# Staging depth of the down-projection activations, x2 reload schedule, and order of the vector engine's split work around the output projection

A Trainium2 kernel in raw Bass, reviewed for correctness before it was run.

## The reference

~~~python
import jax, jax.numpy as jnp
from jax import lax
import numpy as np
D_MODEL = 1024
BATCH = 1
SEQ = 1024
DEPTH = 1
DEC_BATCH = 8
DEC_SEQ = 1
PAST_LEN = 1024
PAGE_SIZE = 128
HEAD_DIM = 64
N_HEADS = 8
N_KV_HEADS = 2
GQA_GROUP = N_HEADS // N_KV_HEADS
WINDOW = 128
D_ATTN = N_HEADS * HEAD_DIM
D_KV = N_KV_HEADS * HEAD_DIM
D_LRU = 256
N_LRU_BLOCKS = 4
LRU_BLOCK = D_LRU // N_LRU_BLOCKS
LRU_CONV = 4
LRU_C = 8.0
D_SC = 256
SC_CONV = 3
D_MIX = D_ATTN + D_LRU + D_SC
D_IN = D_ATTN + 2 * D_KV + 2 * D_LRU + 3 * D_SC
D_FF = 2816
FFN_CONV = 3
EPS = 1e-6
kernel_name = "hymba_style_swa_rglru_shortconv_decoder_step"
def rmsnorm(x, g):
    xf = x.astype(jnp.float32)
    y = xf * lax.rsqrt(jnp.mean(xf * xf, axis=-1, keepdims=True) + EPS)
    return (y * g.astype(jnp.float32)).astype(x.dtype)
def causal_conv(buf, u, w):
    T = u.shape[1]
    K = w.shape[0]
    xp = jnp.concatenate([buf, u], axis=1)
    y = xp[:, 0:T] * w[0]
    for k in range(1, K):
        y = y + xp[:, k:k + T] * w[k]
    return y, xp[:, T:]
def sink_softmax(s, sink):
    m = jnp.maximum(jnp.max(s, axis=-1, keepdims=True), sink)
    p = jnp.exp(s - m)
    return p / (jnp.sum(p, axis=-1, keepdims=True) + jnp.exp(sink - m))
def attn_prompt(q, k, v, sinks):
    B, T, _ = q.shape
    nb = T // WINDOW
    qb = q.reshape(B, nb, WINDOW, N_KV_HEADS, GQA_GROUP, HEAD_DIM)
    kb = k.reshape(B, nb, WINDOW, N_KV_HEADS, HEAD_DIM)
    vb = v.reshape(B, nb, WINDOW, N_KV_HEADS, HEAD_DIM)
    pad = ((0, 0), (1, 0), (0, 0), (0, 0), (0, 0))
    kk = jnp.concatenate([jnp.pad(kb, pad)[:, :-1], kb], axis=2)
    vv = jnp.concatenate([jnp.pad(vb, pad)[:, :-1], vb], axis=2)
    s = jnp.einsum('bnqkgd,bnskd->bnkgqs', qb, kk).astype(jnp.float32) * (HEAD_DIM ** -0.5)
    qi = jnp.arange(WINDOW)[:, None] + WINDOW
    kj = jnp.arange(2 * WINDOW)[None, :]
    diff = qi - kj
    band = (diff >= 0) & (diff <= WINDOW)
    first = (jnp.arange(nb)[:, None, None] == 0) & (kj[None] < WINDOW)
    mask = band[None] & ~first
    s = jnp.where(mask[None, :, None, None], s, -jnp.inf)
    sink = sinks.reshape(N_KV_HEADS, GQA_GROUP)[:, :, None, None].astype(jnp.float32)
    p = sink_softmax(s, sink).astype(v.dtype)
    o = jnp.einsum('bnkgqs,bnskd->bnqkgd', p, vv).reshape(B, T, D_ATTN)
    k_new = k[:, -WINDOW:].reshape(B, WINDOW, N_KV_HEADS, HEAD_DIM)
    v_new = v[:, -WINDOW:].reshape(B, WINDOW, N_KV_HEADS, HEAD_DIM)
    return o, k_new, v_new
def attn_sample(q, k, v, cache_k, cache_v, sinks):
    B, T, _ = q.shape
    W = cache_k.shape[1]
    kk = jnp.concatenate([cache_k, k.reshape(B, T, N_KV_HEADS, HEAD_DIM)], axis=1)
    vv = jnp.concatenate([cache_v, v.reshape(B, T, N_KV_HEADS, HEAD_DIM)], axis=1)
    qg = q.reshape(B, T, N_KV_HEADS, GQA_GROUP, HEAD_DIM)
    s = jnp.einsum('btkgd,bskd->bkgts', qg, kk).astype(jnp.float32) * (HEAD_DIM ** -0.5)
    diff = (W + jnp.arange(T))[:, None] - jnp.arange(W + T)[None, :]
    mask = (diff >= 0) & (diff <= WINDOW)
    s = jnp.where(mask, s, -jnp.inf)
    sink = sinks.reshape(N_KV_HEADS, GQA_GROUP)[:, :, None, None].astype(jnp.float32)
    p = sink_softmax(s, sink).astype(v.dtype)
    o = jnp.einsum('bkgts,bskd->btkgd', p, vv).reshape(B, T, D_ATTN)
    return o, kk[:, -W:], vv[:, -W:]
def rglru(xc, h0, wa, ba, wi, bi, lam):
    B, T, _ = xc.shape
    xh = xc.reshape(B, T, N_LRU_BLOCKS, LRU_BLOCK)
    r = jax.nn.sigmoid(jnp.einsum('btnc,ncd->btnd', xh, wa).reshape(B, T, D_LRU) + ba)
    i = jax.nn.sigmoid(jnp.einsum('btnc,ncd->btnd', xh, wi).reshape(B, T, D_LRU) + bi)
    log_a = -LRU_C * r * jax.nn.softplus(-lam)
    a = jnp.exp(log_a)
    bx = jnp.sqrt(-jnp.expm1(2.0 * log_a)) * (i * xc)
    bx = bx.at[:, 0].add(a[:, 0] * h0)
    def combine(left, right):
        a1, b1 = left
        a2, b2 = right
        return a1 * a2, a2 * b1 + b2
    _, h = lax.associative_scan(combine, (a, bx), axis=1)
    return h, h[:, -1]
def decoder_layer(x, attn_cache, h0, lru_buf, sc_buf, ffn_buf,
                  g_mix, w_in, sinks, lru_conv_w, lru_conv_b, lru_wa, lru_ba, lru_wi, lru_bi,
                  lru_lambda, sc_conv_w, g_out, w_out, g_ffn, w_up, ffn_conv_w, w_down):
    h = rmsnorm(x, g_mix)
    z = h @ w_in
    cuts = np.cumsum([D_ATTN, D_KV, D_KV, D_LRU, D_LRU, D_SC, D_SC]).tolist()
    q, k, v, lru_x, lru_g, sc_b, sc_c, sc_u = jnp.split(z, cuts, axis=-1)
    if attn_cache is None:
        a_out, k_new, v_new = attn_prompt(q, k, v, sinks)
    else:
        a_out, k_new, v_new = attn_sample(q, k, v, attn_cache[0], attn_cache[1], sinks)
    xc, lru_buf_new = causal_conv(lru_buf, lru_x, lru_conv_w)
    hseq, h_last = rglru(xc + lru_conv_b, h0, lru_wa, lru_ba, lru_wi, lru_bi, lru_lambda)
    b_out = hseq * jax.nn.gelu(lru_g)
    sc_conv, sc_buf_new = causal_conv(sc_buf, sc_c * sc_u, sc_conv_w)
    c_out = sc_b * sc_conv
    merged = jnp.concatenate([
        rmsnorm(a_out, g_out[:D_ATTN]),
        rmsnorm(b_out, g_out[D_ATTN:D_ATTN + D_LRU]),
        rmsnorm(c_out, g_out[D_ATTN + D_LRU:])], axis=-1)
    x = x + merged @ w_out
    up = rmsnorm(x, g_ffn) @ w_up
    upc, ffn_buf_new = causal_conv(ffn_buf, up, ffn_conv_w)
    u, gt = jnp.split(upc, 2, axis=-1)
    x = x + (jax.nn.silu(gt) * u) @ w_down
    return x, (k_new, v_new, h_last, lru_buf_new, sc_buf_new, ffn_buf_new)
def setup_inputs(seed: int = 0) -> dict:
    key = jax.random.key(seed)
    ks = jax.random.split(key, 32)
    nrm = jax.random.normal
    f32 = jnp.float32
    win = min(WINDOW, PAST_LEN)
    u = jax.random.uniform(ks[20], (DEPTH, D_LRU), f32, 0.9, 0.999)
    s = u ** (1.0 / LRU_C)
    lam = jnp.log(s) - jnp.log1p(-s)
    return {
        "x_prompt": nrm(ks[0], (BATCH, SEQ, D_MODEL), f32),
        "x_sample": nrm(ks[1], (DEC_BATCH, DEC_SEQ, D_MODEL), f32),
        "cache_k": nrm(ks[2], (DEPTH, DEC_BATCH, win, N_KV_HEADS, HEAD_DIM), f32),
        "cache_v": nrm(ks[3], (DEPTH, DEC_BATCH, win, N_KV_HEADS, HEAD_DIM), f32),
        "state_rglru": 0.5 * nrm(ks[4], (DEPTH, DEC_BATCH, D_LRU), f32),
        "state_lru_conv": 0.5 * nrm(ks[5], (DEPTH, DEC_BATCH, LRU_CONV - 1, D_LRU), f32),
        "state_sconv": 0.5 * nrm(ks[6], (DEPTH, DEC_BATCH, SC_CONV - 1, D_SC), f32),
        "state_ffn_conv": 0.5 * nrm(ks[7], (DEPTH, DEC_BATCH, FFN_CONV - 1, 2 * D_FF), f32),
        "g_mix": 1.0 + 0.02 * nrm(ks[8], (DEPTH, D_MODEL), f32),
        "w_in": nrm(ks[9], (DEPTH, D_MODEL, D_IN), f32) * D_MODEL ** -0.5,
        "sinks": 0.5 * nrm(ks[10], (DEPTH, N_HEADS), f32),
        "lru_conv_w": nrm(ks[11], (DEPTH, LRU_CONV, D_LRU), f32) * LRU_CONV ** -0.5,
        "lru_conv_b": 0.01 * nrm(ks[12], (DEPTH, D_LRU), f32),
        "lru_wa": nrm(ks[13], (DEPTH, N_LRU_BLOCKS, LRU_BLOCK, LRU_BLOCK), f32) * LRU_BLOCK ** -0.5,
        "lru_ba": 0.01 * nrm(ks[14], (DEPTH, D_LRU), f32),
        "lru_wi": nrm(ks[15], (DEPTH, N_LRU_BLOCKS, LRU_BLOCK, LRU_BLOCK), f32) * LRU_BLOCK ** -0.5,
        "lru_bi": 0.01 * nrm(ks[16], (DEPTH, D_LRU), f32),
        "lru_lambda": lam,
        "sc_conv_w": nrm(ks[17], (DEPTH, SC_CONV, D_SC), f32) * SC_CONV ** -0.5,
        "g_out": 1.0 + 0.02 * nrm(ks[18], (DEPTH, D_MIX), f32),
        "w_out": nrm(ks[19], (DEPTH, D_MIX, D_MODEL), f32) * D_MIX ** -0.5,
        "g_ffn": 1.0 + 0.02 * nrm(ks[21], (DEPTH, D_MODEL), f32),
        "w_up": nrm(ks[22], (DEPTH, D_MODEL, 2 * D_FF), f32) * D_MODEL ** -0.5,
        "ffn_conv_w": nrm(ks[23], (DEPTH, FFN_CONV, 2 * D_FF), f32) * FFN_CONV ** -0.5,
        "w_down": nrm(ks[24], (DEPTH, D_FF, D_MODEL), f32) * D_FF ** -0.5,
        "g_final": 1.0 + 0.02 * nrm(ks[25], (D_MODEL,), f32),
    }
def _stack(states, i):
    return jnp.stack([s[i] for s in states])
def reference(x_prompt, x_sample, cache_k, cache_v, state_rglru, state_lru_conv, state_sconv,
              state_ffn_conv, g_mix, w_in, sinks, lru_conv_w, lru_conv_b, lru_wa, lru_ba,
              lru_wi, lru_bi, lru_lambda, sc_conv_w, g_out, w_out, g_ffn, w_up, ffn_conv_w,
              w_down, g_final):
    B = x_prompt.shape[0]
    dt = x_prompt.dtype
    h0_p = jnp.zeros((B, D_LRU), dt)
    lru_buf_p = jnp.zeros((B, LRU_CONV - 1, D_LRU), dt)
    sc_buf_p = jnp.zeros((B, SC_CONV - 1, D_SC), dt)
    ffn_buf_p = jnp.zeros((B, FFN_CONV - 1, 2 * D_FF), dt)
    xp, xs = x_prompt, x_sample
    p_states, s_states = [], []
    for l in range(DEPTH):
        lw = (g_mix[l], w_in[l], sinks[l], lru_conv_w[l], lru_conv_b[l], lru_wa[l], lru_ba[l],
              lru_wi[l], lru_bi[l], lru_lambda[l], sc_conv_w[l], g_out[l], w_out[l], g_ffn[l],
              w_up[l], ffn_conv_w[l], w_down[l])
        xp, sp = decoder_layer(xp, None, h0_p, lru_buf_p, sc_buf_p, ffn_buf_p, *lw)
        xs, ss = decoder_layer(xs, (cache_k[l], cache_v[l]), state_rglru[l], state_lru_conv[l],
                               state_sconv[l], state_ffn_conv[l], *lw)
        p_states.append(sp)
        s_states.append(ss)
    y_prompt = rmsnorm(xp, g_final)
    y_sample = rmsnorm(xs, g_final)
    new_cache_k_prompt = _stack(p_states, 0)
    new_cache_v_prompt = _stack(p_states, 1)
    new_state_rglru_prompt = _stack(p_states, 2)
    new_state_lru_conv_prompt = _stack(p_states, 3)
    new_state_sconv_prompt = _stack(p_states, 4)
    new_state_ffn_conv_prompt = _stack(p_states, 5)
    new_cache_k_sample = _stack(s_states, 0)
    new_cache_v_sample = _stack(s_states, 1)
    new_state_rglru_sample = _stack(s_states, 2)
    new_state_lru_conv_sample = _stack(s_states, 3)
    new_state_sconv_sample = _stack(s_states, 4)
    new_state_ffn_conv_sample = _stack(s_states, 5)
    return (y_prompt, y_sample,
            new_cache_k_prompt, new_cache_v_prompt, new_state_rglru_prompt,
            new_state_lru_conv_prompt, new_state_sconv_prompt, new_state_ffn_conv_prompt,
            new_cache_k_sample, new_cache_v_sample, new_state_rglru_sample,
            new_state_lru_conv_sample, new_state_sconv_sample, new_state_ffn_conv_sample)
_drawn_inputs = setup_inputs
def setup_inputs(seed=0):
    import zlib
    import numpy as np
    out = dict(_drawn_inputs(seed))
    spreads = {}
    factors = {'sinks': 8.0,
     'lru_ba': 8.0,
     'lru_bi': 8.0,
     'g_out': 29.919,
     'g_final': 21.907,
     'g_ffn': 7.19}
    for name, (base, spread) in spreads.items():
        noise = np.random.default_rng([zlib.crc32(name.encode()), seed]).standard_normal(out[name].shape)
        drawn = base * np.exp(spread * noise) if base else spread * noise
        out[name] = __import__('jax').numpy.asarray(drawn.astype(out[name].dtype))
    for name, factor in factors.items():
        out[name] = (out[name] * factor).astype(out[name].dtype)
    return out
~~~

## The kernel before

This version passed the check below.

Parts that the change does not touch are left out, as marked.

~~~python
from contextlib import ExitStack
import numpy as np
import concourse.bass as bass
from concourse import mybir
F32 = mybir.dt.float32
F32R = mybir.dt.float32r
ALU = mybir.AluOpType
ACT = mybir.ActivationFunctionType
P = 128
D = 1024
KD = D // P
SEQ = 1024
NS = 8
T = SEQ + NS
NT = 3
TW = T // NT
LAST = TW - NS
HD = 64
G = 2
HG = 4
WIN = 128
NB = SEQ // WIN
FF = 2816
NF = FF // P
NG = NF // 2
EPS = 1e-6
SCALE = HD ** -0.5
MASKED = -1e30
C_LRU = 8.0
RAW, SPLIT = 3, 2
Z_SLOTS = 16
OUT_SLOT0 = Z_SLOTS
OUT_SLOTS = 2 * KD
FFN_SLOT0 = OUT_SLOT0 + OUT_SLOTS
DOWN_PAIRS = NG - 1
DOWNS = NT * DOWN_PAIRS
DOWN_SLOT0 = FFN_SLOT0 + 2 * NF
LAST_SLOT0 = DOWN_SLOT0 + 2 * DOWNS
N_SLOTS = LAST_SLOT0 + 2
DOWN_BANK = (1, 2, 7, 3, 6, 4, 0, 5)
FIN_BANK = (3, 6, 4, 5)
FIN_FREE = (4, 5, 6, 8)
HALF = KD // 2
SPLIT_OUT = {1: 4, 2: 5, 3: 6, 4: 7, 9: 8, 10: 9, 11: 10, 12: 11, 17: 12, 18: 13, 19: 14, 20: 15}
ENTRIES = (0, 2, 6)
STORED = 2 * DOWN_PAIRS
K_SLOT, LX_SLOTS, LG_SLOTS, V_SLOT, Q_SLOT0, SC_SLOTS, SU_SLOTS, SB_SLOT0 = 0, (1, 3), (2, 4), 5, 6, (10, 12), (11, 13), 14
Z_BLOCK = (0, 6, 7, 8, 9, 1, 2, 3, 4, 5, 10, 11, 13, 14, 12, 15)
FIRST_JOBS = tuple((s, t) for t in range(NT) for s in range(2))
FILL_JOB0 = NT * SC_SLOTS[0]
SB_JOB0 = NT * SB_SLOT0
X_SPLITS = NT * KD
OUT_JOB0 = NT * Z_SLOTS
UNITS = NB * G
FILLS = NT * 6 * KD // UNITS
FIRST_FILLS = 4
SPLIT_AT = {0: 11, 2: 12, 5: 13, 8: 14, 9: 15, 12: OUT_SLOT0, 14: OUT_SLOT0 + 1}
SQ_AT = {5: (0, 1), 6: (2, 3), 7: (4, 5), 8: (6,), 9: (7,), 10: (8, 9), **{o: (o - 1,) for o in range(11, NT * KD)}}
LO_AT = {9: 4, 12: 5, 15: 6, 18: 7, 21: 8, 24: 9, 27: 10}
FIN_LAG = 3
FIN_GROUPS = [(t, g) for t in range(NT) for g in ((range(4), range(4, 8)) if t < NT - 1 else (range(4), range(4, 6), range(6, 7), range(7, 8)))]
FIN_POOL = KD - 2
FIN_ADDED = [(t, m) for t, g in FIN_GROUPS for m in g[1:]]
# ... lines 64 to 91 left out
AFTER, ORDER = pe_tasks()
TASK = {name: n for n, (name, _) in enumerate(ORDER)}
SIDE = [name for name, _ in ORDER if name[0] == "sample" or name in (("norm", "A", 0), ("norm", "C", 0), ("norm", "A", 1))]
MAIN = [name for name, _ in ORDER if name not in SIDE]
SQ_STEPS = (("x", 0), ("x", 1), ("x", 2), ("B", 0), ("A", 0), ("C", 0), ("A", 1), ("C", 1), ("A", 2), ("C", 2))
# ... lines 97 to 122 left out
PARTS = ("a11", "S2", "a12", "S3", "S1", "a21", "a22", "S4")
FIRST_PARTS = ("a12", "a11", "a21", "a22")
SECOND_PARTS = ("S2", "S3", "S1", "S4", "a11", "a12", "a21", "a22")
PART_HOME = ("a11", "S2", "a12", "S3", "S1", "a21", "a22", "S4")
SUMS = ("S1", "S2", "S3", "S4")
PRODUCTS = {
# ... lines 129 to 134 left out
FIRST_PRODUCTS = {
# ... lines 136 to 139 left out
BANK = {"A": 3, "B": 4, "C": 5, "D": 1, "E": 6, "F": 0}
FIRST_ORDER = ("c12", "c22", "c11", "c21", "g2", "u2")
UP_ORDER = ("p1", "g1", "p6", "p2", "g2", "p7", "p5", "u1", "p4", "u2", "p3")
X_PARTS = ("b11", "b21", "b12", "b22", "D2", "D3", "t2a", "t2b", "D4", "D1")
X_MADE = ("b11", "b21", "b12", "b22", "D1", "D3", "D2", "D4", "t2a", "t2b")
FIRST_READS = ("c22", "c21", "c12", "c11", "g", "u")
ACT_READS = ("V1", "c11", "g", "u")
DVE_READS = ("V2", "V3", "c22", "c21", "c12")
# ... lines 148 to 151 left out
def parts_by(n):
    return len(FIRST_PARTS) + len(PARTS) * n
def part_at(n, name):
    if n == 0:
        return FIRST_PARTS.index(name) + 1
# ... lines 157 to 165 left out
def sum_at(n, name):
    return len(SUMS) * (n - 1) + SUMS.index(name) + 1
def raw_of(s):
    return s % RAW if s < FFN_SLOT0 else (FFN_SLOT0 % RAW, (FFN_SLOT0 + 1) % RAW, (FFN_SLOT0 + 2) % RAW, RAW)[(s - FFN_SLOT0) % 4]
def landed_at(s):
# ... lines 171 to 205 left out
def build(nc, dram, outs):
    ctx = ExitStack()
    with ctx:
        def sb(name, shape, dt=F32):
            return ctx.enter_context(nc.sbuf_tensor(name, shape, dt))
        def sem(name):
            return ctx.enter_context(nc.semaphore(name))
# ... lines 213 to 284 left out
        XP = SEQ + 3 + 4 * NS
        XC = XP - 3
# ... lines 287 to 297 left out
        FREE_EARLY = (3, 5)
        PADC = SEQ + 2 + 3 * NS
        YC = PADC - 2
# ... lines 301 to 310 left out
        s_q_own = xc[:, 520:520 + NS * 36].rearrange("p (b r) -> p b r", b=NS)[:, :, 0:HG]
        place[0] = 0
        pad_g, tmp_g, tmp_u, y_g, y_u = scratch(PADC), scratch(YC), scratch(YC), scratch(T), scratch(T)
        pad_u = sb("pad_u", [P, PADC])[:, :]
        raw_view = [r[:, :] for r in raw] + [att[:, 3 * TW:3 * TW + KD * P]]
        v1, v2, v3 = (att[:, o * TW:(o + 1) * TW] for o in range(3))
        act_f = [att[:, 6 * TW:9 * TW], pad_u[:, 0:T]]
        s_flat = zb[:, 8:10, :].rearrange("p k t -> p (k t)")
        part_sum = [s_flat[:, i * HALF * P:(i + 1) * HALF * P] for i in range(len(SUMS))]
        stage = [s_flat[:, o:o + 2 * TW].rearrange("p (c t) -> p c t", c=2) for o in (0, 2 * TW)]
        act_d = nc.dram_tensor("act_d", [STORED, P, T], F32)
        x2_d = nc.dram_tensor("x2_d", [P, KD, T], F32)
        part_hi = {p: split_hi[e // 2][:, (e % 2) * HALF * P:(e % 2 + 1) * HALF * P] for e, p in enumerate(PART_HOME)}
        part_lo = {p: split_lo[e // 2][:, (e % 2) * HALF * P:(e % 2 + 1) * HALF * P] for e, p in enumerate(PART_HOME)}
        low, high = slice(0, HALF), slice(HALF, KD)
        t0, t1, t2 = (slice(t * TW, (t + 1) * TW) for t in range(NT))
        x_made = {"b11": (low, t0), "b21": (high, t0), "b12": (low, t1), "b22": (high, t1), "t2a": (low, t2), "t2b": (high, t2),
                  "D1": (low, t0), "D2": (high, t1), "D3": (low, t1), "D4": (high, t0)}
        x_home = {"b11": (low, t0), "b21": (high, t0), "b22": (high, t1), "b12": (low, t1), "D1": (low, t1), "t2a": (low, t2), "t2b": (high, t2)}
        x_hi = {p: h_hi[:, k, t] for p, (k, t) in x_home.items()} | {
            f"D{d + 2}": hx_hi[:, d * HALF:(d + 1) * HALF, :] for d in range(3)}
        x_lo = {p: h_lo[:, k, t] for p, (k, t) in x_home.items()} | {
            f"D{d + 2}": hx_lo[:, d * HALF:(d + 1) * HALF, :] for d in range(3)}
        x_f = {p: x_sb[:, k, t] for p, (k, t) in x_made.items()}
        psum = ctx.enter_context(nc.psum_tensor("psum", [P, 8 * 512], F32))
        job_ps = [psum[:, 512 * b:512 * b + TW] for b in range(3)]
# ... lines 337 to 372 left out
        lam_ready, c8_ready = sem("lam_ready"), sem("c8_ready")
        scores_done, scores_read = sem("scores_done"), sem("scores_read")
        neg_max_ready, exp_done, probs_ready = sem("neg_max_ready"), sem("exp_done"), sem("probs_ready")
        trans_done, probs_t_ready = sem("trans_done"), sem("probs_t_ready")
        s_ready, s_neg_ready, s_exp_done = sem("s_ready"), sem("s_neg_ready"), sem("s_exp_done")
        xc_ready, decay_ready, bx_ready, root_done, gelu_done = sem("xc_ready"), sem("decay_ready"), sem("bx_ready"), sem("root_done"), sem("gelu_done")
        att_ready, b_ready, c_ready, ab_ready, cm_ready = sem("att_ready"), sem("b_ready"), sem("c_ready"), sem("ab_ready"), sem("cm_ready")
        scratch_free = sem("scratch_free")
        silu_done, act_ready, act_stored = sem("silu_done"), sem("act_ready"), sem("act_stored")
        act_landed = [sem(f"act_landed{p}") for p in range(2)]
        act_hi_ready, act_split = sem("act_hi_ready"), sem("act_split")
        last_hi_ready, last_split = sem("last_hi_ready"), sem("last_split")
        half_done, down_done, down_read = sem("half_done"), sem("down_done"), sem("down_read")
        fin_sq_ready, fin_added, fin_sum_done, fin_root_done = sem("fin_sq_ready"), sem("fin_added"), sem("fin_sum_done"), sem("fin_root_done")
        fin_gain_done, fin_rstd_ready, y_ready, y_last_ready = sem("fin_gain_done"), sem("fin_rstd_ready"), sem("y_ready"), sem("y_last_ready")
        stage_ready, stored, kv_stored = sem("stage_ready"), sem("stored"), sem("kv_stored")
        def tile(t):
            return slice(t * TW, (t + 1) * TW)
        def fin_group(t, m):
# ... lines 392 to 394 left out
        def f32(ap):
            return ap.bitcast(F32)
        block = ctx.enter_context(nc.Block())
        @block.sync
        def _(sp):
            w_dram = dram["w"]
            def load_slot(s):
                u, q = s - FFN_SLOT0, s - DOWN_SLOT0
                if RAW <= s < FFN_SLOT0 + RAW or q >= 4:
                    before = s - (RAW if s < DOWN_SLOT0 else 4)
                    sp.wait_ge(w_hi_ready, split_at(before))
# ... lines 406 to 408 left out
                elif u >= 4:
                    sp.wait_ge(part_lo_ready, parts_by(u // 2 - 2))
                sp.dma_start(raw_view[raw_of(s)], w_dram[block_of(s)]).then_inc(raw_landed[raw_of(s)], 16)
            def store_act(n):
                sp.wait_ge(act_ready, n + 1)
                sp.dma_start(act_d[n], act_f[0]).then_inc(act_stored, 16)
            def load_act(i):
                t, g = divmod(i, DOWN_PAIRS)
                sp.wait_ge(act_stored, 16 * (2 * g + 2))
                if i < 2:
                    sp.wait_ge(part_lo_ready, parts_by(NF - 1))
                else:
                    sp.wait_ge(act_split, i - 1)
                sp.dma_start(stage[i % 2], act_d[2 * g:2 * g + 2, :, t * TW:(t + 1) * TW].rearrange("c p t -> p c t")).then_inc(act_landed[i % 2], 16)
            for p in range(4):
                k = slice(2 * p, 2 * p + 2)
                if p < 2:
                    n = slice(p * KD * P // 2, (p + 1) * KD * P // 2)
                    sp.dma_start(raw[0][:, n], w_dram[Z_BLOCK[0]][:, n]).then_inc((w0_landed, raw_landed[0])[p], 16)
                sp.dma_start(x_sb[:, k, tile(0)], dram["x"][:, k, tile(0)]).then_inc(x0_landed[p], 16)
            load_slot(1)
            for t in range(1, NT):
                sp.dma_start(x_sb[:, :, tile(t)], dram["x"][:, :, tile(t)]).then_inc(x_landed[t], 16)
            for s in range(2, Z_SLOTS):
                load_slot(s)
# ... lines 434 to 452 left out
            for s in range(OUT_SLOT0, FFN_SLOT0 + RAW + 1):
                load_slot(s)
                if s == OUT_SLOT0 + 2:
                    sp.wait_ge(scratch_free, 1)
                    for m in range(FREE_EARLY[0]):
                        sp.dma_start(x_sb[:, m, :], dram["x"][:, m, :]).then_inc(x_back[m], 16)
                if s == OUT_SLOT0 + 3:
                    sp.wait_ge(task_done, done_at(("norm", "A", 1)))
                    for m in range(*FREE_EARLY):
                        sp.dma_start(x_sb[:, m, :], dram["x"][:, m, :]).then_inc(x_back[m], 16)
                    sp.wait_ge(job_read, OUT_JOB0)
                if OUT_SLOT0 + 4 <= s < OUT_SLOT0 + 4 + KD - FREE_EARLY[1]:
                    m = FREE_EARLY[1] + s - OUT_SLOT0 - 4
                    sp.dma_start(x_sb[:, m, :], dram["x"][:, m, :]).then_inc(x_back[m], 16)
                if s == OUT_SLOT0 + 8:
                    sp.wait_ge(stage_ready, 1)
                    for nm, src in (("h_last", h_stage), ("lru_state", lru_stage), ("sc_state", sc_stage)):
                        sp.dma_start(outs[nm], src[:, :, :]).then_inc(stored, 16)
            for n in range(2, NF + 2):
                for s in range(FFN_SLOT0 + 2 * n, FFN_SLOT0 + 2 * n + 2):
                    load_slot(s)
                if 0 <= n - 3 < STORED:
                    store_act(n - 3)
            for i in range(2):
                load_act(i)
            for i in range(2, DOWNS + 1):
                if i < DOWNS:
                    load_act(i)
                for h in range(2):
                    load_slot(DOWN_SLOT0 + 2 * i + h)
                if i == 3:
                    sp.wait_ge(act_ready, NF)
                    sp.wait_ge(state_out, 2 * NF)
                    for t in range(NT):
                        sp.dma_start(x_sb[:, :, tile(t)], x2_d[:, :, tile(t)]).then_inc(x2_back[t], 16)
            sp.dma_start(outs["ffn_tail"], ffn_tail[:, :]).then_inc(stored, 16)
            sp.dma_start(outs["ffn_sample"], ffn_st[:, :]).then_inc(stored, 16)
            for n in range(4 * NT):
                t, m = n // 4, slice(n % 4 * 2, n % 4 * 2 + 2)
                by_pool = 4 * (NT - 2) + FIN_POOL // 2
                if n < by_pool:
                    sp.wait_ge(y_ready, n + 1)
                else:
                    sp.wait_ge(y_last_ready, n + 1 - by_pool)
                sp.dma_start(outs["y"][:, m, tile(t)], x_sb[:, m, tile(t)]).then_inc(stored, 16)
            for t in range(NT):
                sp.wait_ge(x2_stored[t], 16 * HALF)
                sp.wait_ge(x2_back[t], 16)
            sp.wait_ge(act_stored, 16 * STORED)
            sp.wait_ge(kv_stored, 16 * 2)
            sp.wait_ge(stored, 16 * (7 + 4 * NT))
        @block.gpsimd
        def _(pool):
            link = Link(pool, p_link)
# ... lines 507 to 518 left out
            def lo(s):
                pool.wait_ge(w_hi_ready, split_at(s))
                nc.gpsimd.tensor_tensor(split_lo[split_of(s)][:, :], raw_view[raw_of(s)],
                                        f32(split_hi[split_of(s)][:, :]), ALU.subtract).then_inc(w_lo_ready, 1)
            pool.wait_ge(h_ready, X_SPLITS)
            pool.wait_ge(w_lo_ready, 2)
# ... lines 525 to 560 left out
        def _(act):
            link = Link(act, a_link)
            def hi(s):
                act.wait_ge(raw_landed[raw_of(s)], landed_at(s))
                q = s - DOWN_SLOT0
                before = split_before(s)
# ... lines 567 to 570 left out
                elif q >= 4:
                    act.wait_ge(half_done, before - DOWN_SLOT0 + 1)
                nc.scalar.activation(split_hi[split_of(s)][:, :], raw_view[raw_of(s)], ACT.Copy).then_inc(w_hi_ready, 1)
            def square(src, dst):
                nc.scalar.activation(dst, src, ACT.Square).then_inc(sq_ready, 1)
# ... lines 576 to 582 left out
            act.wait_ge(w0_landed, 16)
            nc.scalar.activation(w_hi[0][:, 0:KD * P // 2], raw[0][:, 0:KD * P // 2], ACT.Copy).then_inc(w0_hi_half, 1)
            act.wait_ge(const_landed, 16)
            for t in range(NT):
                if t:
                    act.wait_ge(x_landed[t], 16)
                for k in range(KD):
# ... lines 590 to 593 left out
                    if t == 0 and k == 1:
                        act.wait_ge(raw_landed[0], 16)
                        nc.scalar.activation(w_hi[0][:, KD * P // 2:], raw[0][:, KD * P // 2:], ACT.Copy).then_inc(w_hi_ready, 1)
                if t == 0:
                    hi(1)
                if t == 1:
                    nc.scalar.activation(sq_x[0], x_sb[:, :, tile(0)], ACT.Square).then_inc(sq_ready, 1)
                    hi(2)
            root(("norm", "x", 0), rstd[:, tile(0)], D)
            for t in range(1, NT):
                nc.scalar.activation(sq_x[t], x_sb[:, :, tile(t)], ACT.Square).then_inc(sq_ready, 1)
            hi(3)
            root(("norm", "x", 1), rstd[:, tile(1)], D)
# ... lines 607 to 654 left out
            def probs_t_copy(u):
# ... lines 656 to 658 left out
                if u >= G:
                    nc.scalar.activation(probs_t[:, 0, :], trans_ps[:, 0, :], ACT.Copy)
                nc.scalar.activation(probs_t[:, 1, :], trans_ps[:, 1, :], ACT.Copy).then_inc(probs_t_ready, 1)
            def merged_ab(t):
                act.wait_ge(b_scaled, 1)
# ... lines 664 to 686 left out
            def x2_square(j):
# ... lines 688 to 692 left out
                elif i and t:
                    act.wait_ge(x2_added, (KD - 1) * t)
                nc.scalar.activation(x2_sq[i % 2] if i else x2_sum[t], x_sb[:, m, tile(t)], ACT.Square).then_inc(x2_sq_ready, 1)
                if i % 2:
                    ms = slice(m // 2 * 2, m // 2 * 2 + 2)
                    act.dma_start(x2_d[:, ms, tile(t)], x_sb[:, ms, tile(t)]).then_inc(x2_stored[t], 16)
            def x_part_hi(name):
                act.wait_ge(x_part_made, X_MADE.index(name) + 1)
                if name in ("b11", "b21"):
                    act.wait_ge(job_done, OUT_JOB0 + KD)
# ... lines 703 to 706 left out
                elif name in ("t2a", "t2b"):
                    act.wait_ge(job_done, OUT_JOB0 + 3 * KD)
                nc.scalar.activation(x_hi[name], x_f[name], ACT.Copy).then_inc(x_hi_ready, 1)
            def part(n, name):
                if n == 0 or n == 1 and name in SUMS:
                    act.wait_ge(job_done, last_job(split_before(FFN_SLOT0 + PART_HOME.index(name) // 2)) + 1)
                else:
                    act.wait_ge(product_done, part_used(n - 1, name))
# ... lines 715 to 717 left out
                else:
                    block, half_ = divmod(("a11", "a12", "a21", "a22").index(name), 2)
                    s = FFN_SLOT0 + 2 * n + block
                    act.wait_ge(raw_landed[raw_of(s)], landed_at(s))
                    src = raw_view[raw_of(s)][:, half_ * HALF * P:(half_ + 1) * HALF * P]
                nc.scalar.activation(part_hi[name], src, ACT.Copy).then_inc(part_hi_ready, 1)
            for i in range(UNITS):
                if i >= 2:
# ... lines 726 to 787 left out
            def read_v1(n):
                act.wait_ge(product_done, product_at(n, "p1"))
                if n > 1:
                    act.wait_ge(read_by_dve, dve_read(n - 1, "c21"))
                nc.scalar.activation(v1, bank["A"], ACT.Copy).then_inc(read_by_act, 1)
            def read_c11(n):
                act.wait_ge(product_done, product_at(n, "p2"))
                act.wait_ge(conv_done, 2 * n)
                nc.scalar.activation(pad_g[:, 2:2 + TW], bank["A"], ACT.Copy).then_inc(read_by_act, 1)
            def read_first(name):
                act.wait_ge(product_done, product_at(0, name))
                if name in ("c11", "c12"):
                    act.wait_ge(x_ready, len(X_PARTS))
                pad, t = (pad_g, pad_u)[name[1] == "2"], int(name[2]) - 1
                nc.scalar.activation(pad[:, 2 + t * TW:2 + (t + 1) * TW], bank[FIRST_PRODUCTS[name][2]], ACT.Copy).then_inc(read_by_act, 1)
            def read_rest(n, c):
                act.wait_ge(product_done, product_at(n, ("g2", "u2")[c]))
# ... lines 805 to 807 left out
                pad, src = (pad_g, pad_u)[c], bank["EF"[c]]
                nc.scalar.activation(pad[:, 2 + 2 * TW:2 + SEQ], src[:, 0:LAST], ACT.Copy)
                nc.scalar.activation(samples(pad)[:, :, 2], src[:, LAST:], ACT.Copy).then_inc(read_by_act, 1)
            def tap(n, c):
                act.wait_ge(carried, 2 * n + c + 1)
# ... lines 813 to 816 left out
                    act.wait_ge(conv_done, 2 * (n - 1) + (2, 1)[c])
                k = 3 * (2 * n + c)
                nc.scalar.activation((tmp_g, tmp_u)[c], (pad_g, pad_u)[c][:, 0:YC], ACT.Copy,
                                     scale=ffn_cw[:, k:k + 1]).then_inc(tap_done, 1)
            def silu(n):
                act.wait_ge(conv_done, 2 * n + 2)
                nc.scalar.activation(y_g, y_g, ACT.Silu).then_inc(silu_done, 1)
            def split_act(i):
                e = ENTRIES[i % len(ENTRIES)]
                act.wait_ge(act_landed[i % 2], 16 * (i // 2 + 1))
                if i < len(ENTRIES):
                    act.wait_ge(product_done, product_at(NF - 1, "p1" if i < 2 else "p2"))
                else:
                    act.wait_ge(half_done, 2 * (i - len(ENTRIES)) + 2)
                nc.scalar.activation(h_hi[:, e:e + 2, tile(0)], stage[i % 2], ACT.Copy).then_inc(act_hi_ready, 1)
            def split_last(c):
                act.wait_ge(act_ready, STORED + c + 1)
                act.wait_ge(product_done, product_at(NF - 1, UP_ORDER[-1]))
                nc.scalar.activation(h_hi[:, 4 + c, :], act_f[c], ACT.Copy).then_inc(last_hi_ready, 1)
            root(("norm", "X", 2), rstd[:, tile(2)], D)
            read_first("c22")
            x_part_hi("t2a")
            x_part_hi("t2b")
            x_part_hi("D4")
# ... lines 841 to 888 left out
            def fin_square(t, m):
# ... lines 890 to 896 left out
                else:
                    if g >= 4:
                        act.wait_ge(fin_sum_done, g - 3)
                    dst = fin_total(g)
                nc.scalar.activation(dst, x_sb[:, m, tile(t)], ACT.Square).then_inc(fin_sq_ready, 1)
            def fin_gain(t, m):
                act.wait_ge(fin_sq_ready, KD * t + m + 1)
# ... lines 904 to 924 left out
        def _(dve):
            V = nc.vector
            link = Link(dve, v_link)
            def sq_tree(which, t, n, sq):
                dve.wait_ge(sq_ready, SQ_STEPS.index((which, t)) + 1)
                while n > 2:
                    n //= 2
# ... lines 932 to 936 left out
            def w_lo_ffn(s):
                dve.wait_ge(w_hi_ready, split_at(s))
                V.tensor_tensor(split_lo[split_of(s)][:, :], raw_view[raw_of(s)], f32(split_hi[split_of(s)][:, :]),
                                ALU.subtract).then_inc(w_lo_ready, 1)
            def samples(pad, k):
                return pad[:, SEQ + k - 1:SEQ + k - 1 + k * NS].rearrange("p (b k) -> p b k", b=NS)
            def x_split(t, ks):
                for k in ks:
                    dve.wait_ge(h_hi_ready, KD * t + k + 1)
                    V.scalar_tensor_tensor(out=h_lo[:, k, tile(t)], in0=x_sb[:, k, tile(t)],
                                           scalar=gain_mix[:, k:k + 1], in1=f32(h_hi[:, k, tile(t)]),
                                           op0=ALU.mult, op1=ALU.subtract).then_inc(h_ready, 1)
            def evac(j, dst, sample_dst=None):
                t = z_job(j)[1]
# ... lines 951 to 961 left out
            dve.wait_ge(w0_hi_half, 1)
            V.tensor_tensor(w_lo[0][:, h0_], raw[0][:, h0_], f32(w_hi[0][:, h0_]), ALU.subtract).then_inc(w0_lo_half, 1)
            x_split(0, range(2))
            dve.wait_ge(w_hi_ready, 1)
            V.tensor_tensor(w_lo[0][:, h1_], raw[0][:, h1_], f32(w_hi[0][:, h1_]), ALU.subtract).then_inc(w_lo_ready, 1)
            x_split(0, range(2, KD))
            w_lo_ffn(1)
# ... lines 969 to 1043 left out
            def sc_conv(c, part):
                tmp, out, w = conv_t[:, 0:YC], y_c[c], lambda k: sc_cw[:, c, k:k + 1]
                if part == 0:
                    V.tensor_copy(sc_stage[:, c, 0:2], pad3[:, SEQ:SEQ + 2])
                    stage = V.tensor_copy(sc_stage[:, c, 2:].rearrange("p (b k) -> p b k", b=NS), samples(pad3, 3)[:, :, 1:3])
                    if c:
                        stage.then_inc(stage_ready, 1)
                    link(V.tensor_scalar(tmp, pad3[:, 0:YC], w(0), None, ALU.mult))
                    link(V.scalar_tensor_tensor(out=tmp, in0=pad3[:, 1:1 + YC], scalar=w(1), in1=tmp,
# ... lines 1053 to 1128 left out
            for j in range(len(FIRST_JOBS), FILL_JOB0):
# ... lines 1130 to 1159 left out
                if j == 25:
                    dve.wait_ge(sq_ready, SQ_STEPS.index(("B", 0)) + 1)
                    V.tensor_tensor(sq_b[:, 0, :], sq_b[:, 0, :], sq_b[:, 1, :], ALU.add).then_inc(sq_sum_ready, 1)
                if j in LO_AT:
# ... lines 1164 to 1225 left out
            def x_norm(t, name):
                ks = range(HALF) if name in ("b11", "b12", "t2a") else range(HALF, KD)
                dve.wait_ge(x2_stored[t], 16 * HALF)
                for k in ks:
                    ins = V.scalar_tensor_tensor(out=x_sb[:, k, tile(t)], in0=x_sb[:, k, tile(t)], scalar=gain_ffn[:, k:k + 1],
                                                 in1=rstd[:, tile(t)], op0=ALU.mult, op1=ALU.mult)
                ins.then_inc(x_part_made, 1)
            def x_diff(name, a, b, op):
                dve.wait_ge(x_part_made, X_MADE.index(name))
                V.tensor_tensor(x_f[name], x_f[a], x_f[b], op).then_inc(x_part_made, 1)
            def x_part_lo(name):
                dve.wait_ge(x_hi_ready, X_PARTS.index(name) + 1)
                V.tensor_tensor(x_lo[name], x_f[name], f32(x_hi[name]), ALU.subtract).then_inc(x_ready, 1)
            def out_evac(j):
                t, m = j // KD, out_block(j)
                dve.wait_ge(job_done, OUT_JOB0 + j + 1)
                dve.wait_ge(x_back[m], 16)
                V.tensor_tensor(x_sb[:, m, tile(t)], job_ps[(OUT_JOB0 + j) % 3], x_sb[:, m, tile(t)],
                                ALU.add).then_inc(job_read, 1)
            for i in range(UNITS):
                if i:
                    rescale(i - 1)
                score_max(i)
                if i == 0:
                    reciprocal(("norm", "B", NT - 1), rstd_b[:, tile(NT - 1)])
                if i == 2:
                    b_scale()
                if i - 1 in SPLIT_AT and SPLIT_AT[i - 1] < Z_SLOTS:
                    w_lo_ffn(SPLIT_AT[i - 1])
# ... lines 1255 to 1285 left out
            sq_tree("A", 1, HG, sq_a01)
            w_lo_ffn(OUT_SLOT0 + 1)
            for o in range(NT * KD):
                if o == 0:
                    w_lo_ffn(OUT_SLOT0 + 2)
                elif o in SPLIT_OUT:
                    w_lo_ffn(OUT_SLOT0 + SPLIT_OUT[o])
                for j in SQ_AT.get(o, ()):
                    x2_add(j)
                if o == 17:
                    x_norm(1, "b12")
                if o == 18:
                    x_part_lo("b12")
                if o == 2:
                    sq_tree("C", 1, 2, sq_c)
                out_evac(o)
                if o < 2:
                    att_evac(UNITS - 2 + o)
                if o == 0:
# ... lines 1305 to 1330 left out
                    c_lo(2)
                if o == 12:
                    reciprocal(("norm", "X", 0), rstd[:, tile(0)])
                if o == 13:
                    x_norm(0, "b11")
                if o == 14:
                    x_norm(0, "b21")
                if o == 15:
                    x_part_lo("b11")
                    x_part_lo("b21")
                if o == 16:
                    reciprocal(("norm", "X", 1), rstd[:, tile(1)])
                if o == 17:
                    x_norm(1, "b22")
                if o == 18:
                    x_part_lo("b22")
                if o == 19:
                    x_diff("D1", "b11", "b12", ALU.subtract)
                if o == 20:
                    x_diff("D3", "b12", "b22", ALU.subtract)
                    x_diff("D2", "b22", "D1", ALU.add)
                if o == 21:
                    x_diff("D4", "b21", "D2", ALU.subtract)
            def raw_part(n, name):
                block, half_ = divmod(("a11", "a12", "a21", "a22").index(name), 2)
                return raw_view[raw_of(FFN_SLOT0 + 2 * n + block)][:, half_ * HALF * P:(half_ + 1) * HALF * P]
            def part_add(n, name):
                a, b = {"S1": ("a21", "a22"), "S2": ("a11", "S1"), "S3": ("a11", "a21"), "S4": ("a12", "S2")}[name]
                if name == "S1":
                    for s in (FFN_SLOT0 + 2 * n, FFN_SLOT0 + 2 * n + 1):
                        dve.wait_ge(raw_landed[raw_of(s)], landed_at(s))
                if b in SUMS:
                    dve.wait_ge(part_sum_ready, sum_at(n, b))
                right = part_sum[SUMS.index(b)] if b in SUMS else raw_part(n, b)
                V.tensor_tensor(part_sum[SUMS.index(name)], raw_part(n, a), right, ALU.add).then_inc(part_sum_ready, 1)
            def part_rest(n, name):
                dve.wait_ge(part_hi_ready, part_at(n, name))
                whole = part_sum[SUMS.index(name)] if name in SUMS else raw_part(n, name)
                V.tensor_tensor(part_lo[name], whole, f32(part_hi[name]), ALU.subtract).then_inc(part_lo_ready, 1)
            def read_v2(n):
                dve.wait_ge(product_done, product_at(n, "p6"))
                dve.wait_ge(read_by_act, act_read(n, "V1"))
                V.tensor_tensor(v2, v1, bank["B"], ALU.subtract).then_inc(read_by_dve, 1)
            def read_v3(n):
                dve.wait_ge(product_done, product_at(n, "p7"))
                V.tensor_tensor(v3, bank["B"], v1, ALU.subtract).then_inc(read_by_dve, 1)
            def read_c22(n):
                dve.wait_ge(product_done, product_at(n, "p5"))
                dve.wait_ge(read_by_dve, dve_read(n, "V3"))
                V.tensor_tensor(pad_u[:, 2 + TW:2 + 2 * TW], v3, bank["C"], ALU.subtract).then_inc(read_by_dve, 1)
            def read_c21(n):
                dve.wait_ge(product_done, product_at(n, "p4"))
                V.tensor_tensor(pad_u[:, 2:2 + TW], bank["B"], v1, ALU.subtract).then_inc(read_by_dve, 1)
            def read_c12(n):
                dve.wait_ge(product_done, product_at(n, "p3"))
# ... lines 1386 to 1399 left out
                dve.wait_ge(silu_done, n + 1)
                if 0 < n <= STORED:
                    dve.wait_ge(act_stored, 16 * n)
                if n == NF - 1:
                    dve.wait_ge(state_out, 2 * NF)
                V.tensor_tensor(act_f[max(n - STORED, 0)], y_g, y_u, ALU.mult).then_inc(act_ready, 1)
            def act_rest(i):
                e = ENTRIES[i % len(ENTRIES)]
                dve.wait_ge(act_hi_ready, i + 1)
                V.tensor_tensor(h_lo[:, e:e + 2, tile(0)], stage[i % 2], f32(h_hi[:, e:e + 2, tile(0)]), ALU.subtract).then_inc(act_split, 1)
            def last_rest(c):
                dve.wait_ge(last_hi_ready, c + 1)
                V.tensor_tensor(h_lo[:, 4 + c, :], act_f[c], f32(h_hi[:, 4 + c, :]), ALU.subtract).then_inc(last_split, 1)
            def down_evac(n):
                t, m = divmod(n % (NT * KD), KD)
                dve.wait_ge(down_done, n + 1)
                if n < NT * KD:
                    dve.wait_ge(x2_back[t], 16)
                src = down_ps[m] if n < NT * KD else fin_ps[n % 4]
                V.tensor_tensor(x_sb[:, m, tile(t)], src, x_sb[:, m, tile(t)], ALU.add).then_inc(down_read, 1)
            for name in FIRST_PARTS[0:3]:
                part_rest(0, name)
            x2_add(NT * KD - 1)
            part_rest(0, "a22")
            x_part_lo("D2")
            x_part_lo("D3")
            reciprocal(("norm", "X", 2), rstd[:, tile(2)])
            x_norm(2, "t2a")
            x_norm(2, "t2b")
            x_part_lo("t2a")
            x_part_lo("t2b")
            x_part_lo("D4")
            x_part_lo("D1")
            for name in SUMS:
                part_add(1, name)
            for name in SECOND_PARTS[0:4]:
                part_rest(1, name)
            for name in SECOND_PARTS[4:6]:
                part_rest(1, name)
# ... lines 1439 to 1528 left out
        def _(pe):
# ... lines 1530 to 1592 left out
            def task(name):
# ... lines 1594 to 1602 left out
                if kind == "norm":
# ... lines 1604 to 1607 left out
                    else:
                        pe.wait_ge(sq_sum_ready, SQ_STEPS.index((which, 0 if which == "B" else t)) + 1)
                        total = {"x": sq_x[t][:, 0, :], "B": sq_b[:, 0, tile(t)], "A": (sq_a if t > 1 else sq_a01)[:, 0, :],
                                 "C": (sq_c if t else sq_c0)[:, 0, :]}[which]
# ... lines 1612 to 1702 left out
            for j in range(NT * KD):
                t, m = divmod(j, KD)
                s = out_slot(j)
                J = OUT_JOB0 + j
# ... lines 1707 to 1728 left out
            def first_product(name):
                *pairs, to = FIRST_PRODUCTS[name]
                for c, (part, x) in enumerate(pairs):
                    pe.wait_ge(part_lo_ready, part_at(0, part))
                    pe.wait_ge(x_ready, X_PARTS.index(x) + 1)
                    for k in range(HALF):
                        cols = slice(k * P, (k + 1) * P)
# ... lines 1736 to 1739 left out
            def product(n, name):
                part, x, to, fresh = PRODUCTS[name]
                pe.wait_ge(part_lo_ready, part_at(n, part))
                pe.wait_ge(x_ready, len(X_PARTS))
                if name == "p2":
# ... lines 1745 to 1762 left out
            def down_pair(i):
                t, g = divmod(i, DOWN_PAIRS)
                e = ENTRIES[i % len(ENTRIES)]
                pe.wait_ge(act_split, i + 1)
                for m in range(KD):
                    s = DOWN_SLOT0 + 2 * i + m // 4
# ... lines 1769 to 1799 left out
            def fin_sum(n):
# ... lines 1801 to 1805 left out
                if len(ms) > 1:
                    pe.wait_ge(fin_added, FIN_ADDED.index((t, m)) + 1)
                else:
                    pe.wait_ge(fin_sq_ready, n + 1)
# ... lines 1810 to 1826 left out
_OUTS = {
# ... lines 1828 to 1837 left out
def kernel(**inputs):
# ... lines 1839 to 1859 left out
    sink_s[0:32] = np.tile(sinks.reshape(G, HG).T, (NS, 1))
# ... lines 1861 to 1874 left out
    dram = {n[3:]: nc.dram_tensor(n, z.shape, F32, kind="ExternalInput").ap() for n, z in arrays.items()}
    outs = {n: nc.dram_tensor(f"out_{n}", s, F32, kind="ExternalOutput").ap() for n, s in _OUTS.items()}
# ... lines 1877 to 1898 left out
~~~

## The change

The change gives the down projection a third staging buffer for the stored activations, in space the FFN part sums no longer need, so each load is issued one pair earlier. The x2 reload is spread over trips 5, 7 and 9 instead of arriving as one burst that competes with weight loads. On the vector engine, the low parts of `a12` and `a11` move into the end of the output-projection loop, and the low part of `b21` moves one step later. The first FFN products should then start sooner, with the arithmetic unchanged.

~~~diff
--- before.py
+++ after.py
@@ -316,9 +316,9 @@
         v1, v2, v3 = (att[:, o * TW:(o + 1) * TW] for o in range(3))
         act_f = [att[:, 6 * TW:9 * TW], pad_u[:, 0:T]]
         s_flat = zb[:, 8:10, :].rearrange("p k t -> p (k t)")
         part_sum = [s_flat[:, i * HALF * P:(i + 1) * HALF * P] for i in range(len(SUMS))]
-        stage = [s_flat[:, o:o + 2 * TW].rearrange("p (c t) -> p c t", c=2) for o in (0, 2 * TW)]
+        stage = [s_flat[:, o:o + 2 * TW].rearrange("p (c t) -> p c t", c=2) for o in (0, 2 * TW, 4 * TW)]
         act_d = nc.dram_tensor("act_d", [STORED, P, T], F32)
         x2_d = nc.dram_tensor("x2_d", [P, KD, T], F32)
         part_hi = {p: split_hi[e // 2][:, (e % 2) * HALF * P:(e % 2 + 1) * HALF * P] for e, p in enumerate(PART_HOME)}
         part_lo = {p: split_lo[e // 2][:, (e % 2) * HALF * P:(e % 2 + 1) * HALF * P] for e, p in enumerate(PART_HOME)}
@@ -378,9 +378,9 @@
         xc_ready, decay_ready, bx_ready, root_done, gelu_done = sem("xc_ready"), sem("decay_ready"), sem("bx_ready"), sem("root_done"), sem("gelu_done")
         att_ready, b_ready, c_ready, ab_ready, cm_ready = sem("att_ready"), sem("b_ready"), sem("c_ready"), sem("ab_ready"), sem("cm_ready")
         scratch_free = sem("scratch_free")
         silu_done, act_ready, act_stored = sem("silu_done"), sem("act_ready"), sem("act_stored")
-        act_landed = [sem(f"act_landed{p}") for p in range(2)]
+        act_landed = [sem(f"act_landed{p}") for p in range(3)]
         act_hi_ready, act_split = sem("act_hi_ready"), sem("act_split")
         last_hi_ready, last_split = sem("last_hi_ready"), sem("last_split")
         half_done, down_done, down_read = sem("half_done"), sem("down_done"), sem("down_read")
         fin_sq_ready, fin_added, fin_sum_done, fin_root_done = sem("fin_sq_ready"), sem("fin_added"), sem("fin_sum_done"), sem("fin_root_done")
@@ -414,13 +414,13 @@
                 sp.dma_start(act_d[n], act_f[0]).then_inc(act_stored, 16)
             def load_act(i):
                 t, g = divmod(i, DOWN_PAIRS)
                 sp.wait_ge(act_stored, 16 * (2 * g + 2))
-                if i < 2:
+                if i < 3:
                     sp.wait_ge(part_lo_ready, parts_by(NF - 1))
                 else:
-                    sp.wait_ge(act_split, i - 1)
-                sp.dma_start(stage[i % 2], act_d[2 * g:2 * g + 2, :, t * TW:(t + 1) * TW].rearrange("c p t -> p c t")).then_inc(act_landed[i % 2], 16)
+                    sp.wait_ge(act_split, i - 2)
+                sp.dma_start(stage[i % 3], act_d[2 * g:2 * g + 2, :, t * TW:(t + 1) * TW].rearrange("c p t -> p c t")).then_inc(act_landed[i % 3], 16)
             for p in range(4):
                 k = slice(2 * p, 2 * p + 2)
                 if p < 2:
                     n = slice(p * KD * P // 2, (p + 1) * KD * P // 2)
@@ -472,20 +472,21 @@
                 for s in range(FFN_SLOT0 + 2 * n, FFN_SLOT0 + 2 * n + 2):
                     load_slot(s)
                 if 0 <= n - 3 < STORED:
                     store_act(n - 3)
-            for i in range(2):
+            for i in range(3):
                 load_act(i)
             for i in range(2, DOWNS + 1):
-                if i < DOWNS:
-                    load_act(i)
+                if i + 1 < DOWNS:
+                    load_act(i + 1)
                 for h in range(2):
                     load_slot(DOWN_SLOT0 + 2 * i + h)
-                if i == 3:
+                if i == 5:
                     sp.wait_ge(act_ready, NF)
                     sp.wait_ge(state_out, 2 * NF)
-                    for t in range(NT):
-                        sp.dma_start(x_sb[:, :, tile(t)], x2_d[:, :, tile(t)]).then_inc(x2_back[t], 16)
+                if i in (5, 7, 9):
+                    t = (i - 5) // 2
+                    sp.dma_start(x_sb[:, :, tile(t)], x2_d[:, :, tile(t)]).then_inc(x2_back[t], 16)
             sp.dma_start(outs["ffn_tail"], ffn_tail[:, :]).then_inc(stored, 16)
             sp.dma_start(outs["ffn_sample"], ffn_st[:, :]).then_inc(stored, 16)
             for n in range(4 * NT):
                 t, m = n // 4, slice(n % 4 * 2, n % 4 * 2 + 2)
@@ -822,14 +823,14 @@
                 act.wait_ge(conv_done, 2 * n + 2)
                 nc.scalar.activation(y_g, y_g, ACT.Silu).then_inc(silu_done, 1)
             def split_act(i):
                 e = ENTRIES[i % len(ENTRIES)]
-                act.wait_ge(act_landed[i % 2], 16 * (i // 2 + 1))
+                act.wait_ge(act_landed[i % 3], 16 * (i // 3 + 1))
                 if i < len(ENTRIES):
                     act.wait_ge(product_done, product_at(NF - 1, "p1" if i < 2 else "p2"))
                 else:
                     act.wait_ge(half_done, 2 * (i - len(ENTRIES)) + 2)
-                nc.scalar.activation(h_hi[:, e:e + 2, tile(0)], stage[i % 2], ACT.Copy).then_inc(act_hi_ready, 1)
+                nc.scalar.activation(h_hi[:, e:e + 2, tile(0)], stage[i % 3], ACT.Copy).then_inc(act_hi_ready, 1)
             def split_last(c):
                 act.wait_ge(act_ready, STORED + c + 1)
                 act.wait_ge(product_done, product_at(NF - 1, UP_ORDER[-1]))
                 nc.scalar.activation(h_hi[:, 4 + c, :], act_f[c], ACT.Copy).then_inc(last_hi_ready, 1)
@@ -1241,8 +1242,15 @@
                 dve.wait_ge(job_done, OUT_JOB0 + j + 1)
                 dve.wait_ge(x_back[m], 16)
                 V.tensor_tensor(x_sb[:, m, tile(t)], job_ps[(OUT_JOB0 + j) % 3], x_sb[:, m, tile(t)],
                                 ALU.add).then_inc(job_read, 1)
+            def raw_part(n, name):
+                block, half_ = divmod(("a11", "a12", "a21", "a22").index(name), 2)
+                return raw_view[raw_of(FFN_SLOT0 + 2 * n + block)][:, half_ * HALF * P:(half_ + 1) * HALF * P]
+            def part_rest(n, name):
+                dve.wait_ge(part_hi_ready, part_at(n, name))
+                whole = part_sum[SUMS.index(name)] if name in SUMS else raw_part(n, name)
+                V.tensor_tensor(part_lo[name], whole, f32(part_hi[name]), ALU.subtract).then_inc(part_lo_ready, 1)
             for i in range(UNITS):
                 if i:
                     rescale(i - 1)
                 score_max(i)
@@ -1291,8 +1299,10 @@
                 elif o in SPLIT_OUT:
                     w_lo_ffn(OUT_SLOT0 + SPLIT_OUT[o])
                 for j in SQ_AT.get(o, ()):
                     x2_add(j)
+                if o == NT * KD - 1:
+                    part_rest(0, "a11")
                 if o == 17:
                     x_norm(1, "b12")
                 if o == 18:
                     x_part_lo("b12")
@@ -1336,10 +1346,10 @@
                 if o == 14:
                     x_norm(0, "b21")
                 if o == 15:
                     x_part_lo("b11")
+                if o == 16:
                     x_part_lo("b21")
-                if o == 16:
                     reciprocal(("norm", "X", 1), rstd[:, tile(1)])
                 if o == 17:
                     x_norm(1, "b22")
                 if o == 18:
@@ -1350,11 +1360,10 @@
                     x_diff("D3", "b12", "b22", ALU.subtract)
                     x_diff("D2", "b22", "D1", ALU.add)
                 if o == 21:
                     x_diff("D4", "b21", "D2", ALU.subtract)
-            def raw_part(n, name):
-                block, half_ = divmod(("a11", "a12", "a21", "a22").index(name), 2)
-                return raw_view[raw_of(FFN_SLOT0 + 2 * n + block)][:, half_ * HALF * P:(half_ + 1) * HALF * P]
+                if o == 22:
+                    part_rest(0, "a12")
             def part_add(n, name):
                 a, b = {"S1": ("a21", "a22"), "S2": ("a11", "S1"), "S3": ("a11", "a21"), "S4": ("a12", "S2")}[name]
                 if name == "S1":
                     for s in (FFN_SLOT0 + 2 * n, FFN_SLOT0 + 2 * n + 1):
@@ -1362,12 +1371,8 @@
                 if b in SUMS:
                     dve.wait_ge(part_sum_ready, sum_at(n, b))
                 right = part_sum[SUMS.index(b)] if b in SUMS else raw_part(n, b)
                 V.tensor_tensor(part_sum[SUMS.index(name)], raw_part(n, a), right, ALU.add).then_inc(part_sum_ready, 1)
-            def part_rest(n, name):
-                dve.wait_ge(part_hi_ready, part_at(n, name))
-                whole = part_sum[SUMS.index(name)] if name in SUMS else raw_part(n, name)
-                V.tensor_tensor(part_lo[name], whole, f32(part_hi[name]), ALU.subtract).then_inc(part_lo_ready, 1)
             def read_v2(n):
                 dve.wait_ge(product_done, product_at(n, "p6"))
                 dve.wait_ge(read_by_act, act_read(n, "V1"))
                 V.tensor_tensor(v2, v1, bank["B"], ALU.subtract).then_inc(read_by_dve, 1)
@@ -1405,9 +1410,9 @@
                 V.tensor_tensor(act_f[max(n - STORED, 0)], y_g, y_u, ALU.mult).then_inc(act_ready, 1)
             def act_rest(i):
                 e = ENTRIES[i % len(ENTRIES)]
                 dve.wait_ge(act_hi_ready, i + 1)
-                V.tensor_tensor(h_lo[:, e:e + 2, tile(0)], stage[i % 2], f32(h_hi[:, e:e + 2, tile(0)]), ALU.subtract).then_inc(act_split, 1)
+                V.tensor_tensor(h_lo[:, e:e + 2, tile(0)], stage[i % 3], f32(h_hi[:, e:e + 2, tile(0)]), ALU.subtract).then_inc(act_split, 1)
             def last_rest(c):
                 dve.wait_ge(last_hi_ready, c + 1)
                 V.tensor_tensor(h_lo[:, 4 + c, :], act_f[c], f32(h_hi[:, 4 + c, :]), ALU.subtract).then_inc(last_split, 1)
             def down_evac(n):
@@ -1416,10 +1421,9 @@
                 if n < NT * KD:
                     dve.wait_ge(x2_back[t], 16)
                 src = down_ps[m] if n < NT * KD else fin_ps[n % 4]
                 V.tensor_tensor(x_sb[:, m, tile(t)], src, x_sb[:, m, tile(t)], ALU.add).then_inc(down_read, 1)
-            for name in FIRST_PARTS[0:3]:
-                part_rest(0, name)
+            part_rest(0, "a21")
             x2_add(NT * KD - 1)
             part_rest(0, "a22")
             x_part_lo("D2")
             x_part_lo("D3")
~~~

## The check

The check is the build for the chip, then a run in the instruction-level simulator with its race detector on. The run must end, and the outputs must be finite and agree with the reference within bounds. The ways it can end:

A. it passes
B. a data race: two accesses to the same memory (SBUF, PSUM or DRAM) that nothing orders, a PSUM bank conflict among them
C. a semaphore race: a wait that different increments can meet, or an increment or clear that is not ordered with a wait and can change what the wait sees
D. deadlock or hang: instructions wait on each other for ever, whether the build finds the cycle, the simulator stops, or the run times out
E. NaN or inf turns up in an output or on the way
F. wrong values: finite, but they differ from the reference by more than the check allows
G. a read of memory that was never written or still holds another tile's data, or an access out of bounds
H. the build refuses the kernel: no space, an operand or instruction that the hardware rules do not allow, or a check of the builder such as low-precision accumulation
I. the chip stops the program with an error

## The review, before the run

**Space for the third stage.** `s_flat` is two rows of `zb`. With T = 1032 and TW = 344 that is 2064 columns. The stages start at 0, 688 and 1376, and the last ends at 2064, an exact fit if a `zb` row is T wide. `stage[2]` overlaps `part_sum[2]` (1024:1536) and `part_sum[3]` (1536:2048). Load 2 now waits `part_lo_ready >= parts_by(NF - 1)` = 4 + 8·21 = 172, which is every low part. Each low part follows its high part on ScalarE, and every sum is read by then. Columns 2048:2064 are newly used; no visible view claims them late, but some aliases are hidden.

**Reuse of a stage.** Load i reuses the buffer of pair i-3. It waits `act_split >= i - 2`, the value `act_rest(i-3)` sets, and `act_rest` follows `split_act` through `act_hi_ready`. Both readers are finished.

**`act_landed`.** There are 30 loads over three semaphores, ten each, and the waits are `16 * (i // 3 + 1)`. A later load on the same semaphore is gated by `act_split`, so two transfers never share one in flight. Loader, `split_act` and `act_rest` all moved to `% 3`.

**Sync engine order.** Loads 0 to 2 come first, then `load_act(i + 1)` for i = 2..28 covers 3..29, each once. On trip i the wait is `act_split >= i - 1`, the same value as before, ahead of the same weight slots. No new cycle arises there.

**x2 reload.** The waits on `act_ready` and `state_out` stand at i = 5, before all three reloads in program order, so `x_sb` is overwritten no earlier than before. Trip 9 needs `act_split >= 8`, meaning `act_rest(7)`, which needs pair 4 done. Tile 0 needs pairs 0..9 before `down_evac(0)` can wait on `x2_back[0]`. The reloads do not depend on an evacuation. Each tile has its own semaphore.

**Order of low parts.** `FIRST_PARTS` is a12, a11, a21, a22. The new issue order is a12 at the end of o = 22, a11 at the start of o = 23, then a21 and a22 after the loop. The `part_lo_ready` counts still name the right parts. `x_ready` keeps b11 (15), b21 (16), b12 and b22 (18). `b21` is overwritten by `D4` only at o = 21.

**Early part writes.** The low buffers may still feed output jobs. `part(0, name)` on ScalarE waits `job_done` for the last job on that split buffer and the raw landing. `part_rest` waits `part_hi_ready`, so both orders carry over. The `SPLIT_OUT` pattern suggests a11 and a12 reuse the buffers of jobs 20 and 21, and the last output low split is issued at o = 20. Even job 23 only needs the bank freed by `out_evac(20)`.

**Least trusted place.** VectorE now blocks on `part_hi_ready` 1 and 2 before `out_evac(23)`. If ScalarE issued `part(0, "a12")` or `part(0, "a11")` after `x2_square(23)`, which needs that evacuation, the two engines would wait for ever. That part of the ScalarE program is hidden. The old VectorE order ran three part rests, then `x2_add(NT * KD - 1)`, then a22. That fits a ScalarE order with those parts before the last square. `x2_add(22)` needs only `out_evac(22)`, already issued.

**Other.** `raw_part` and `part_rest` are now defined before first use. Their operands and shapes are unchanged, and so are the numerics. One more semaphore is needed.

Chances: A 75%, B 7%, C 2%, D 11%, E 1%, F 1%, G 1%, H 2%, I 0%.

Forecast: A.

## The result

The version passed the check. It also gave the right result on a Trainium2 chip.

## Which parts matter

Each of these was run through the same check:

- the change without its part at lines 418 to 487 (from `if i < 2:`) of the kernel before: deadlocked ("DeadlockException: Deadlock detected! / simulate(): machine quiescent with 17 timeline(s) still parked — deadlock: /   core 0 I-11613: parked on SemWait { wait: SyncWait { sync_type: semaphore, id: 198, ant_name: Some("act_split"), wait_mode: sem_ge_imm, wait_value: Some(3), wait_reg: None }, receive_overhead_ns: 12 }")
- the change without its part at lines 826 to 831 (from `act.wait_ge(act_landed[i % 2], 16 * (i // 2 + 1))`) of the kernel before: deadlocked ("DeadlockException: Deadlock detected! / simulate(): machine quiescent with 17 timeline(s) still parked — deadlock: /   core 0 I-11817: parked on SemWait { wait: SyncWait { sync_type: semaphore, id: 198, ant_name: Some("act_split"), wait_mode: sem_ge_imm, wait_value: Some(7), wait_reg: None }, receive_overhead_ns: 12 }")
- the change without its part at lines 1366 to 1421 (from `def part_rest(n, name):`) of the kernel before: failed with a data race ("RaceCondition: Single-core race (core 0) / WRITE(w_lo1) without proper synchronization with prior op WRITE(w_lo1) which is DVE instruction #613, but this WRITE is only synchronized with DVE instructions through #612. / Prior Instruction I-4087 : DVE TensorTensor wait:S[part_hi_ready]>=1 out=[dt.float32r@w_lo1_set:[[1024, 128], [1, 512]]] in=[dt.float32@raw2_set+512:[[1024, 128], [1, 512]], dt.float32@w_hi1_set:[[1024, 128], [1, 512]]] op=AluOpType.subtract  update:S[part_lo_ready]++1")

## Why

Three things had to agree: where a load lands, which semaphore announces it, and which count allows the buffer's reuse. A fourth is that each low part of the first FFN step is made exactly once. Three runs, each with one part left out, bear on the semaphores and the low parts; none tests the stage index or the reuse count apart.

**Load and reader use the same index.** Load i signals `act_landed[i % 3]`, and `split_act(i)` waits `16 * (i // 3 + 1)` on the same one.
- Without the sync-engine part, load 2 signals `act_landed[0]`. In code order ScalarE's `split_act(2)` comes first and waits for 16 on `act_landed[2]`, which nothing increments. `act_rest(2)`, which gives the third `act_split`, follows it. `load_act(4)` (old `act_split >= i - 1`) and `down_pair(2)` (`act_split >= i + 1`) both need 3. The tool reports a wait for 3; which of the two it names is not shown.
- Without the `split_act` part, the readers alternate over two semaphores and the loads over three.
  - `split_act(2)` needs `act_landed[0]` at 32, from load 3, and `split_act(4)` needs 48, from load 6. Both arrive, one or two loads late.
  - `split_act(6)` needs 64, from load 9. Load 9 waits `act_split >= 7`, which only `act_rest(6)` gives, after `split_act(6)`. That is a cycle.
  - The tool reports a wait for 7. `down_pair(6)` waits for 7 as well.

**Reuse of a stage.** `load_act` waits `act_split >= i - 2`, the increment of `act_rest(i - 3)`, the last reader of that buffer. So loads i and i + 3, which share a semaphore, are never in flight together. A wait of `i - 3` would release the buffer one pair early; not run.

**First use of stage 2.** Columns 1376:2064 overlap `part_sum[2]` and `part_sum[3]`. `if i < 3` holds load 2 until `parts_by(NF - 1)` = 172 low parts, the end of the part sums' life. Leaving `i < 2` would give load 2 a wait for `act_split >= 0`, which holds nothing by itself; load 2 would still come behind the 172 waits of loads 0 and 1 in the sync engine's order; not run.

**Each low part once.** `part_rest(0, "a12")` now runs at the end of o = 22 and `part_rest(0, "a11")` in o = 23. After the loop only `a21` and `a22` remain.
- With the old trailing loop kept, the code writes `a12` and `a11` twice each. The race is on `w_lo1`.
- The prior write waits `part_hi_ready>=1` and reads `raw2_set+512`. `part_at(0, "a12")` is 1. FFN_SLOT0 = 32 gives `raw2`, and `a12` is the second half of that block. `PART_HOME` index 2 gives buffer 1. So the prior write is the `a12` one.
- The detector did not accept VectorE's program order between two writes of the same bytes.
- Two extra increments would also have spoiled every `part_lo_ready` count from the third on. That run stopped at the race and does not show it. It also kept `stage[i % 2]` in `act_rest`, a second fault it does not test apart.

**Count order.** The new order is still `a12`, `a11`, `a21`, `a22`, which matches `FIRST_PARTS`. PE waits on `part_at(0, part)`, which counts in that order.

**VectorE blocking before the last evacuation.** Job 23 needs the bank of job 20, and `out_evac(20)` and all the output low splits in `SPLIT_OUT` are issued before o = 22. The ScalarE order there is not printed; the passing run settles that no hang arises.

**x2 reload.** Trips 5, 7 and 9 come behind the same two waits. Trip 9's `load_act(10)` needs `act_split >= 8`, so pair 4 done; its weight slots also wait for the high parts of slots `DOWN_SLOT0 + 14` and `+ 15`, whose code is partly hidden. None of the printed waits is on an evacuation. The spread alone, and the move of `b21` to o = 16, were not run separately. Nothing printed shows whether either saves time.

## On a chip

The version also gave the right result on a Trainium2 chip, but one good run does not cover every DMA timing. The Trainium skill's page "DMA: Bandwidth & Descriptors" says that two DMAs in flight on one semaphore can satisfy a wait before the earlier data has landed. Here the code rules that out for the stage loads, through `act_split >= i - 2`.

## The review in hindsight

The forecast was right. The step that decided it was tying load i to `act_rest(i-3)` through `act_split`, together with seeing that loader, `split_act` and `act_rest` had all moved to `% 3`. Two of the runs with a part left out break on the second of these, where loader and `split_act` disagree on the index, and the reported waits for 3 and 7 fit a trace of the counts.

The review also wrote out the new issue order of the low parts and matched it to `FIRST_PARTS`. It did not say that each part must be made once only. The third run shows that a second `a12` write is reported as a race on `w_lo1`.

The sentence "The `SPLIT_OUT` pattern suggests a11 and a12 reuse the buffers of jobs 20 and 21" was an inference from `SPLIT_OUT` and `PART_HOME`; `split_of`, `split_before` and `last_job`, which would settle it, are not printed. The argument after it, that job 23 needs only the bank freed by `out_evac(20)`, does not need that inference. The place named as least trusted, VectorE waiting on ScalarE before `out_evac(23)`, held in the run.

## What to carry to other kernels

When a ring of buffers grows, check the slot index, the landing semaphore with its count, and the reuse count at every reader and writer. Then step the mixed case through a few trips: a mismatch can run for several trips before it locks, as it did here at pair 6. When a step moves earlier in a stream, remove it from its old place, because a second write on the same engine that no wait orders after the first was reported here as a race, and its extra increment shifts the counts. Keep its place in the order that the semaphore counts name.
